# Pacing of the first expert's weight loads behind routing traffic, and deeper lookahead of the gathered sum in the combine phase

A Trainium2 kernel in raw Bass, reviewed for correctness before it was run.

## The reference

~~~python
import math
import jax
import jax.numpy as jnp
from jax import lax
import numpy as np
D_MODEL = 1024
BATCH = 1
SEQ = 1024
DEPTH = 1
CHUNK = 64
PLE_DIM = 256
EPS = 1e-6
SSM_WIDTH = D_MODEL // 2
SSM_GROUP = 16
SSM_GROUPS = SSM_WIDTH // SSM_GROUP
SSM_STATE = 64
DT_MIN = 1e-3
DT_MAX = 1e-1
N_HEADS = 8
HEAD_DIM = 64
ATTN_WIDTH = N_HEADS * HEAD_DIM
IDX_HEADS = 8
IDX_DIM = 32
TOPK_MAX = 256
Q_BLOCK = 128
ROPE_THETA = 10000.0
IN_SIZES = (SSM_WIDTH, ATTN_WIDTH, ATTN_WIDTH, ATTN_WIDTH, IDX_HEADS * IDX_DIM, IDX_DIM, IDX_HEADS, D_MODEL, D_MODEL)
IN_COLS = sum(IN_SIZES)
N_EXPERTS = 32
TOP_K = 4
D_FF = D_MODEL
SWIGLU_LIMIT = 7.0
SWIGLU_ALPHA = 1.702
kernel_name = 'hybrid_s5_dsa_moe_ple_block'
def rmsnorm(x, g):
    xf = x.astype(jnp.float32)
    y = xf * lax.rsqrt(jnp.mean(xf * xf, axis=-1, keepdims=True) + EPS)
    return (y * g.astype(jnp.float32)).astype(x.dtype)
def rope(x, pos):
    d = x.shape[-1]
    half = d // 2
    inv = ROPE_THETA ** (-jnp.arange(half, dtype=jnp.float32) * 2.0 / d)
    ang = pos.astype(jnp.float32)[:, None] * inv[None, :]
    cos = jnp.cos(ang)[:, None, :]
    sin = jnp.sin(ang)[:, None, :]
    x1 = x[..., :half].astype(jnp.float32)
    x2 = x[..., half:].astype(jnp.float32)
    out = jnp.concatenate([x1 * cos - x2 * sin, x2 * cos + x1 * sin], axis=-1)
    return out.astype(x.dtype)
def split_in(z):
    pts = np.cumsum(IN_SIZES)[:-1].tolist()
    return jnp.split(z, pts, axis=-1)
def s5_scan(u, lam_re, lam_im, log_dt, b_re, b_im, c_re, c_im, d_skip):
    f32 = jnp.float32
    lam = lax.complex(lam_re.astype(f32), lam_im.astype(f32))
    dt = jnp.exp(log_dt.astype(f32))[:, None]
    lam_bar = jnp.exp(lam * dt)
    b = lax.complex(b_re.astype(f32), b_im.astype(f32))
    b_bar = ((lam_bar - 1.0) / lam)[..., None] * b
    c = lax.complex(c_re.astype(f32), c_im.astype(f32))
    def combine(e1, e2):
        a1, s1 = e1
        a2, s2 = e2
        return a1 * a2, a2 * s1 + s2
    def per_seq(u_seq):
        bu = jnp.einsum('gph,lgh->lgp', b_bar, u_seq.astype(f32))
        a = jnp.broadcast_to(lam_bar, bu.shape)
        _, states = lax.associative_scan(combine, (a, bu), axis=0)
        return jnp.einsum('ghp,lgp->lgh', c, states).real
    y = lax.map(per_seq, u)
    y = y + d_skip.astype(f32) * u.astype(f32)
    return y.astype(u.dtype)
def dsa_attention(q, k, v, q_idx, k_idx, w_idx):
    f32 = jnp.float32
    bsz, seq = q.shape[0], q.shape[1]
    topk = min(TOPK_MAX, seq // 4)
    key_chunk = jnp.arange(seq) // CHUNK
    scale = HEAD_DIM ** -0.5
    idx_scale = (IDX_HEADS * IDX_DIM) ** -0.5
    kf = k_idx.astype(f32)
    gather = jax.vmap(lambda t, i: t[i])
    def block(start):
        q_chunk = (start + jnp.arange(Q_BLOCK)) // CHUNK
        qb = lax.dynamic_slice_in_dim(q, start, Q_BLOCK, axis=1)
        qib = lax.dynamic_slice_in_dim(q_idx, start, Q_BLOCK, axis=1).astype(f32)
        wb = lax.dynamic_slice_in_dim(w_idx, start, Q_BLOCK, axis=1).astype(f32) * idx_scale
        dots = jnp.einsum('bthd,bsd->bths', qib, kf)
        score = jnp.einsum('bth,bths->bts', wb, jax.nn.relu(dots))
        allowed = key_chunk[None, :] <= q_chunk[:, None]
        score = jnp.where(allowed[None], score, -jnp.inf)
        _, sel = lax.top_k(score, topk)
        valid = key_chunk[sel] <= q_chunk[None, :, None]
        kg = gather(k, sel)
        vg = gather(v, sel)
        logits = jnp.einsum('bthd,btjhd->bthj', qb, kg).astype(f32) * scale
        logits = jnp.where(valid[:, :, None, :], logits, -jnp.inf)
        probs = jax.nn.softmax(logits, axis=-1).astype(v.dtype)
        return jnp.einsum('bthj,btjhd->bthd', probs, vg)
    starts = jnp.arange(seq // Q_BLOCK) * Q_BLOCK
    out = lax.map(block, starts)
    return jnp.moveaxis(out, 0, 1).reshape(bsz, seq, N_HEADS * HEAD_DIM)
def moe(h, w_router, b_router, w_gate, b_gate, w_up, b_up, w_down, b_down):
    bsz, seq, d = h.shape
    t = h.reshape(-1, d)
    logits = (t @ w_router + b_router).astype(jnp.float32)
    top_val, top_idx = lax.top_k(logits, TOP_K)
    weights = jax.nn.softmax(top_val, axis=-1)
    flat_e = top_idx.reshape(-1)
    order = jnp.argsort(flat_e)
    e_sorted = flat_e[order]
    xs = t[order // TOP_K]
    sizes = jnp.bincount(flat_e, length=N_EXPERTS).astype(jnp.int32)
    g = lax.ragged_dot(xs, w_gate, sizes) + b_gate[e_sorted]
    u = lax.ragged_dot(xs, w_up, sizes) + b_up[e_sorted]
    g = jnp.minimum(g, SWIGLU_LIMIT)
    u = jnp.clip(u, -SWIGLU_LIMIT, SWIGLU_LIMIT)
    a = (u + 1.0) * (g * jax.nn.sigmoid(SWIGLU_ALPHA * g))
    ys = lax.ragged_dot(a, w_down, sizes) + b_down[e_sorted]
    inv = jnp.argsort(order)
    y = ys[inv].reshape(-1, TOP_K, d)
    out = jnp.einsum('tk,tkd->td', weights.astype(y.dtype), y)
    return out.reshape(bsz, seq, d)
def setup_inputs(seed: int = 0) -> dict:
    key = jax.random.key(seed)
    ks = iter(jax.random.split(key, 40))
    f32 = jnp.float32
    def nrm(shape, scale):
        return jax.random.normal(next(ks), shape, f32) * scale
    def gain(shape):
        return 1.0 + nrm(shape, 0.05)
    nl, G, P, H, D, E = DEPTH, SSM_GROUPS, SSM_STATE, SSM_GROUP, D_MODEL, N_EXPERTS
    x = nrm((BATCH, SEQ, D), 1.0)
    p = nrm((DEPTH, BATCH, SEQ, PLE_DIM), 1.0)
    w_in = nrm((nl, D, IN_COLS), D ** -0.5)
    b_gates = nrm((nl, 2 * D), 0.01)
    n_idx = jnp.arange(P, dtype=f32)
    lam_re = -0.5 + nrm((nl, G, P), 0.01)
    lam_im = jnp.pi * n_idx + nrm((nl, G, P), 0.01)
    log_dt = jax.random.uniform(next(ks), (nl, G), f32, math.log(DT_MIN), math.log(DT_MAX))
    b_re = nrm((nl, G, P, H), (2 * H) ** -0.5)
    b_im = nrm((nl, G, P, H), (2 * H) ** -0.5)
    c_re = nrm((nl, G, H, P), (2 * P) ** -0.5)
    c_im = nrm((nl, G, H, P), (2 * P) ** -0.5)
    d_skip = nrm((nl, G, H), 1.0)
    w_glu = nrm((nl, SSM_WIDTH, SSM_WIDTH), SSM_WIDTH ** -0.5)
    b_glu = nrm((nl, SSM_WIDTH), 0.01)
    w_ssm_br = nrm((nl, SSM_WIDTH, D), SSM_WIDTH ** -0.5)
    w_attn_br = nrm((nl, ATTN_WIDTH, D), ATTN_WIDTH ** -0.5)
    w_o = nrm((nl, D, D), D ** -0.5)
    norm_mix = gain((nl, D))
    norm_ffn = gain((nl, D))
    w_router = nrm((nl, D, E), D ** -0.5)
    b_router = nrm((nl, E), 0.01)
    w_gate = nrm((nl, E, D, D_FF), D ** -0.5)
    b_gate = nrm((nl, E, D_FF), 0.01)
    w_up = nrm((nl, E, D, D_FF), D ** -0.5)
    b_up = nrm((nl, E, D_FF), 0.01)
    w_down = nrm((nl, E, D_FF, D), D_FF ** -0.5)
    b_down = nrm((nl, E, D), 0.01)
    w_ple_gate = nrm((nl, D, D), D ** -0.5)
    w_ple_proj = nrm((nl, PLE_DIM, D), PLE_DIM ** -0.5)
    norm_final = gain((D,))
    return {'x': x, 'p': p, 'w_in': w_in, 'b_gates': b_gates, 'lam_re': lam_re, 'lam_im': lam_im,
            'log_dt': log_dt, 'b_re': b_re, 'b_im': b_im, 'c_re': c_re, 'c_im': c_im, 'd_skip': d_skip,
            'w_glu': w_glu, 'b_glu': b_glu, 'w_ssm_br': w_ssm_br, 'w_attn_br': w_attn_br, 'w_o': w_o,
            'norm_mix': norm_mix, 'norm_ffn': norm_ffn, 'w_router': w_router, 'b_router': b_router,
            'w_gate': w_gate, 'b_gate': b_gate, 'w_up': w_up, 'b_up': b_up, 'w_down': w_down,
            'b_down': b_down, 'w_ple_gate': w_ple_gate, 'w_ple_proj': w_ple_proj, 'norm_final': norm_final}
def reference(x, p, w_in, b_gates, lam_re, lam_im, log_dt, b_re, b_im, c_re, c_im, d_skip,
              w_glu, b_glu, w_ssm_br, w_attn_br, w_o, norm_mix, norm_ffn, w_router, b_router,
              w_gate, b_gate, w_up, b_up, w_down, b_down, w_ple_gate, w_ple_proj, norm_final):
    bsz, seq, _ = x.shape
    pos = jnp.arange(seq)
    r = x
    for i in range(DEPTH):
        h = rmsnorm(r, norm_mix[i])
        z = h @ w_in[i]
        u_ssm, q, k, v, q_idx, k_idx, w_idx, z_gs, z_ga = split_in(z)
        u_ssm = u_ssm.reshape(bsz, seq, SSM_GROUPS, SSM_GROUP)
        y_ssm = s5_scan(u_ssm, lam_re[i], lam_im[i], log_dt[i], b_re[i], b_im[i],
                        c_re[i], c_im[i], d_skip[i]).reshape(bsz, seq, SSM_WIDTH)
        y_ssm = jax.nn.gelu(y_ssm)
        y_ssm = y_ssm * jax.nn.sigmoid(y_ssm @ w_glu[i] + b_glu[i])
        br_ssm = y_ssm @ w_ssm_br[i]
        q = rope(q.reshape(bsz, seq, N_HEADS, HEAD_DIM), pos)
        k = rope(k.reshape(bsz, seq, N_HEADS, HEAD_DIM), pos)
        v = v.reshape(bsz, seq, N_HEADS, HEAD_DIM)
        q_idx = rope(q_idx.reshape(bsz, seq, IDX_HEADS, IDX_DIM), pos)
        k_idx = rope(k_idx[:, :, None, :], pos)[:, :, 0, :]
        y_attn = dsa_attention(q, k, v, q_idx, k_idx, w_idx)
        br_attn = y_attn @ w_attn_br[i]
        g_ssm = jax.nn.sigmoid(z_gs + b_gates[i, :D_MODEL])
        g_attn = jax.nn.sigmoid(z_ga + b_gates[i, D_MODEL:])
        r = r + (g_ssm * br_ssm + g_attn * br_attn) @ w_o[i]
        h2 = rmsnorm(r, norm_ffn[i])
        r = r + moe(h2, w_router[i], b_router[i], w_gate[i], b_gate[i], w_up[i], b_up[i],
                    w_down[i], b_down[i])
        r = r + jax.nn.sigmoid(r @ w_ple_gate[i]) * (p[i] @ w_ple_proj[i])
    return rmsnorm(r, norm_final)
_drawn_inputs = setup_inputs
def setup_inputs(seed=0):
    import zlib
    import numpy as np
    out = dict(_drawn_inputs(seed))
    spreads = {}
    factors = {'b_gates': 6.444,
     'lam_re': 200.0,
     'b_glu': 16.857,
     'b_gate': 8.0,
     'b_up': 8.0,
     'b_down': 8.0,
     'lam_im': 22.232,
     'log_dt': 26.392,
     'b_re': 21.949,
     'b_im': 26.712,
     'c_re': 24.987,
     'c_im': 27.548}
    for name, (base, spread) in spreads.items():
        noise = np.random.default_rng([zlib.crc32(name.encode()), seed]).standard_normal(out[name].shape)
        drawn = base * np.exp(spread * noise) if base else spread * noise
        out[name] = jnp.asarray(drawn.astype(out[name].dtype))
    for name, factor in factors.items():
        out[name] = (out[name] * factor).astype(out[name].dtype)
    return out
~~~

## The kernel before

This version passed the check below.

Parts that the change does not touch are left out, as marked.

~~~python
import math
from contextlib import ExitStack
from types import SimpleNamespace
import numpy as np
import concourse.bass as bass
from concourse import mybir
F32 = mybir.dt.float32
BF16 = mybir.dt.bfloat16
U32 = mybir.dt.uint32
I32 = mybir.dt.int32
ALU = mybir.AluOpType
ACT = mybir.ActivationFunctionType
AX = mybir.AxisListType
P = 128
D = 1024
SEQ = 1024
EPS = 1e-6
KC = D // P
TT = SEQ // P
HALF = 512
GROUPS, GCH, STATE = 32, 16, 64
SSM = GROUPS * GCH
PAIRS = GROUPS // 2
STEP = P // GCH
CHUNKS = SEQ // STEP
HEADS, HD = 8, 64
AW = HEADS * HD
IH, ID = 8, 32
TOPK = 256
PLE = 256
EXPERTS, TOP = 32, 4
FF = 1024
SWIGLU_LIMIT = 7.0
C_U, C_Q, C_K, C_V = 0, SSM, SSM + AW, SSM + 2 * AW
C_QI = SSM + 3 * AW
C_KI = C_QI + IH * ID
C_WI = C_KI + ID
C_GS = C_WI + IH
C_GA = C_GS + D
NI = IH * ID + ID + IH
NEG = -1e30
MAGIC = 12582912.0
# ... lines 43 to 47 left out
def own_sem(nc, sems, name):
    sems.append(nc.alloc_semaphore(name))
# ... lines 50 to 68 left out
def norm_and_ssm(nc, I, S, hT, y2T, psb, const):
    ctx, sems = ExitStack(), []
    with ctx:
        sb = lambda n, s, d=F32: ctx.enter_context(nc.sbuf_tensor("a_" + n, s, d))
# ... lines 73 to 102 left out
        ssq_done, rstd_done, h_done = sem("ssq"), sem("rstd"), sem("h")
        x_in, w_in_, par_in = [sem(f"x_in{i}") for i in range(TT)], sem("w_in"), sem("par_in")
        lam_in, b_in, c_in = sem("lam_in"), sem("b_in"), sem("c_in")
        dve_step, act_step = sem("dve_step"), sem("act_step")
# ... lines 107 to 124 left out
        def _(sp):
# ... lines 126 to 131 left out
            for i in range(TT):
                sp.dma_start(x_all[:, i, :], I["x"][0, i * P:(i + 1) * P, :]).then_inc(x_in[i], 16)
            sp.dma_start(w_u[:, :, :], I["w_in"][0][:, C_U:C_U + SSM].rearrange("(k p) n -> p k n", p=P)).then_inc(w_in_, 16)
            for b in range(4):
# ... lines 136 to 168 left out
        def _(act):
# ... lines 170 to 180 left out
            for i in range(TT):
                act.wait_ge(x_in[i], 16)
                nc.scalar.activation(u_grp[:, 0:D // CHUNKS, :].rearrange("p g c -> p (g c)"), x_all[:, i, :], ACT.Square, accum_out=ssq[:, 0, i:i + 1]).then_inc(ssq_done, 1)
                act.wait_ge(ssq_done, i + 1)
# ... lines 185 to 481 left out
def attention(nc, I, S, hT, y2T, oT, psb, const):
    ctx, sems = ExitStack(), []
    with ctx:
        sb = lambda n, s, d=F32: ctx.enter_context(nc.sbuf_tensor("b_" + n, s, d))
# ... lines 486 to 491 left out
        VP = 3 * HD
# ... lines 493 to 516 left out
        N_QK = 2 * TT
# ... lines 518 to 706 left out
        def _(pe):
# ... lines 708 to 733 left out
            for n in range(N_QK + TT + 2):
                kind, t = 1 + n // TT, n % TT
                if n < N_QK + TT:
                    if t == 0:
                        pe.wait_ge(w_in_[kind % 2], 16 * (kind // 2 + 1))
                    if 4 <= n < N_QK + 4:
                        pe.wait_ge(raw_done, n - 3)
                    elif n >= N_QK + 4:
                        pe.wait_ge(v_used, n - 3 - N_QK)
                    for k in range(KC):
# ... lines 744 to 776 left out
            for p, a in enumerate(passes):
# ... lines 778 to 780 left out
                for n in range(-a.depth, a.n + 1):
# ... lines 782 to 791 left out
                    if 0 <= n < a.n:
                        i, h = a.heads[n]
                        pe.wait_ge(a.e_done, n + 1)
                        if a.depth == 2 and n >= 1:
                            pe.wait_ge(a.pt_act, n)
                            pe.wait_ge(a.pt_dve, n)
                        elif a.depth > 2 and n >= 2:
                            pe.wait_ge(a.pt_act, n - 1)
                        for b in range(i + 1):
# ... lines 801 to 837 left out
NT = 208
WIDTHS = (128, 136, 144, 160, NT)
NT2 = NT - P
ITEMS = (SEQ * TOP + EXPERTS * (NT - 1)) // NT
LIST = -(-((ITEMS + 1) * NT) // P) * P
REC = 4
NO_ROW = SEQ * TOP
# ... lines 845 to 852 left out
def route_buffers(space):
# ... lines 854 to 865 left out
    R = SimpleNamespace()
    R.logits = sb("logits", [P, TT, EXPERTS])
    R.tri16, R.ones16 = sb("tri16", [P, P], BF16), sb("ones16", [P, P], BF16)
    R.iota_e, R.iota_w = sb("iota_e", [P, EXPERTS]), sb("iota_w", [P, 1])
    R.rec = sb("rec", [P, TT, TOP, REC])
    R.v8, R.i8 = sb("v8", [P, TT, 8]), sb("i8", [P, TT, 8], U32)
    R.i4f = sb("i4f", [P, TT, TOP])
    R.wts, R.wsum = sb("wts", [P, TT, TOP]), sb("wsum", [P, 2, TT])
    R.hot = sb("hot", [P, TOP, TT, EXPERTS])
    R.hsum, R.hsum16 = sb("hsum", [P, TT, EXPERTS]), sb("hsum16", [P, TT, EXPERTS], BF16)
    R.place, R.picked = sb("place", [P, TT, EXPERTS]), sb("picked", [P, TT, EXPERTS])
    R.cnt = sb("cnt", [P, 9, EXPERTS])
    R.slot_f, R.slot_u = sb("slot_f", [P, TOP, TT]), sb("slot_u", [P, TOP, TT], U32)
    R.item_e, R.cls, R.item_i = sb("item_e", [P, 1]), sb("cls", [P, 1]), sb("item_i", [P, 2], I32)
    return R
def mix_and_route(nc, I, S, oT, mixT, R, bias_all, psb, const):
    ctx, sems = ExitStack(), []
    with ctx:
        sb = lambda n, s, d=F32: ctx.enter_context(nc.sbuf_tensor("c_" + n, s, d))
# ... lines 885 to 905 left out
        gm_in = [sem(f"gm_in{s}") for s in range(2)]
        x_in = [sem(f"x_in{s}") for s in range(2)]
        br_ready, mix_done = sem("br_ready"), sem("mix_done")
        o_ready, r1_done, sq_done, h2_done = sem("o_ready"), sem("r1_done"), sem("sq_done"), sem("h2_done")
# ... lines 910 to 915 left out
        def _(sp):
# ... lines 917 to 926 left out
            for i in range(TT + 1):
                if i < TT:
                    if i >= 2:
                        sp.wait_ge(r1_done, i - 1)
                    sp.dma_start(x_t[:, i % 2, :], I["x"][0, i * P:(i + 1) * P, :]).then_inc(x_in[i % 2], 16)
                if i >= 1:
                    rows = slice((i - 1) * P, i * P)
# ... lines 934 to 939 left out
        def _(pool):
# ... lines 941 to 949 left out
            pool.dma_start(S["list"].rearrange("(p n) r -> p n r", p=P), empty[:, :, :]).then_inc(list_clear, 16)
            g.iota(rec[:, :, :, 0].bitcast(U32), pattern=[[P, TT], [0, TOP]], base=0, channel_multiplier=1).then_inc(pool_step, 1)
            g.iota(rec[:, :, :, 1].bitcast(U32), pattern=[[P * TOP, TT], [1, TOP]], base=0, channel_multiplier=TOP).then_inc(pool_step, 1)
            pool.wait_ge(list_clear, 16)
        @block.scalar
# ... lines 955 to 976 left out
        def _(dve):
# ... lines 978 to 989 left out
            for i in range(TT + 1):
                if i < TT:
                    dve.wait_ge(x_in[i % 2], 16 * (i // 2 + 1))
                    dve.wait_ge(o_ready, i + 1)
                    if i >= 2:
# ... lines 995 to 1006 left out
        @block.tensor
        def _(pe):
            mm = nc.tensor.matmul
            pe.wait_ge(b_in, 48)
            for j in range(6):
                last = nc.tensor.transpose(psb[4 + j // 2][:, (j % 2) * P:(j % 2 + 1) * P], b_nat[:, j, :], ident)
            last.then_inc(bt_ready, 1)
            pe.wait_ge(w_in_, 16)
            for m in range(2 * KC):
                b, t = m // 2, m % 2
                if m >= 4:
                    pe.wait_ge(mix_done, m - 3)
                for k in range(4):
                    last = mm(psb[m % 4][:, :], w_ab[:, k, b * P:(b + 1) * P], oT[:, k, t * HALF:(t + 1) * HALF], start=k == 0, stop=k == 3)
                last.then_inc(br_ready, 1)
            pe.wait_ge(wo_in, 16)
            pe.wait_ge(mix_done, 2 * KC)
            pe.wait_ge(par_in, 64)
            for i in range(TT + 2):
                if i < TT:
                    if i >= 2:
                        pe.wait_ge(r1_done, i - 1)
                    for b in range(2):
                        for k in range(KC):
                            last = mm(psb[2 * (i % 2) + b][:, :], mixT[:, k, i * P:(i + 1) * P], w_o[:, k, b * HALF:(b + 1) * HALF], start=k == 0, stop=k == KC - 1)
                    last.then_inc(o_ready, 1)
                if 1 <= i <= TT:
                    pe.wait_ge(h2_done, i)
                    for b in range(2):
                        if i >= 2:
                            pe.wait_ge(ht_used, 2 * (i - 2) + b + 1)
                        for k in range(4):
                            last = nc.tensor.transpose(psb[4 + b][:, k * P:(k + 1) * P], h2[:, (i - 1) % 2, (4 * b + k) * P:(4 * b + k + 1) * P], ident)
                        last.then_inc(ht_ready, 1)
                if i >= 2:
                    n = i - 2
                    pe.wait_ge(ht_used, 2 * n + 2)
                    if n >= 2:
                        pe.wait_ge(lg_done, n - 1)
                    for k in range(KC):
                        last = mm(psb[6 + n % 2][:, 0:EXPERTS], h2T[:, n % 2, k, :], w_r[:, k, :], start=k == 0, stop=k == KC - 1)
                    last.then_inc(lg_ready, 1)
    clear_sems(nc, sems)
CW = 256
NCW = D // CW
def experts(nc, I, S, R, items_sb, class_sb, bias_all, psb, const):
    ctx, sems = ExitStack(), []
    with ctx:
        sb = lambda n, s, d=F32: ctx.enter_context(nc.sbuf_tensor("d_" + n, s, d))
        sem = lambda n: own_sem(nc, sems, "d_" + n)
        w_g, w_u, w_d = (sb(n, [P, NCW, KC, CW]) for n in ("w_g", "w_u", "w_d"))
        x_rows, x_rows2 = sb("x_rows", [P, D]), sb("x_rows2", [NT2, D])
        xT = sb("xT", [P, KC, NT])
        aT = sb("aT", [P, KC, NT])
        yT = sb("yT", [P, 2, NT])
        y_rows, y_rows2 = sb("y_rows", [P, D]), sb("y_rows2", [NT2, D])
        g_sb, s_sb, u_sb = sb("g_sb", [P, 2, NT]), sb("s_sb", [P, 2, NT]), sb("u_sb", [P, 2, NT])
        nxt, nxt2 = sb("nxt", [P, REC]), sb("nxt2", [NT2, REC])
        cur, cur2 = sb("cur", [P, REC]), sb("cur2", [NT2, REC])
        b_nxt, b_cur = sb("b_nxt", [P, 3, KC]), sb("b_cur", [P, 3, KC])
        e_sb = sb("e_sb", [1, 1], I32)
        PK = PLE // P
        w_proj = sb("w_proj", [P, PK, D])
        p_all = sb("p_all", [P, TT, PLE])
        pT = sb("pT", [P, 2, PK, P])
        pp = sb("pp", [P, 2, D])
        ident = const["ident"]
        sh_done, e_done, routed = sem("sh_done"), sem("e_done"), sem("routed")
        hs_done, pos_ready, slots_done, items_done = sem("hs_done"), sem("pos_ready"), sem("slots_done"), sem("items_done")
        list_out, item_out, item_back = sem("list_out"), sem("item_out"), sem("item_back")
        ple_in, p_ready, pt_done, pp_ready, pp_done = (sem(n) for n in ("ple_in", "p_ready", "pt_done", "pp_ready", "pp_done"))
        pp_out = [sem(f"pp_out{s}") for s in range(2)]
        wg_in, wu_in, wd_in = ([sem(f"{n}{c}") for c in range(NCW)] for n in ("wg_in", "wu_in", "wd_in"))
        e_in, b_in, list_in, x_in, x2_in, y_out = (sem(n) for n in ("e_in", "b_in", "list_in", "x_in", "x2_in", "y_out"))
        dve_step = sem("dve_step")
        rows_clear = sem("rows_clear")
        sp_held, pool_held = sem("sp_held"), sem("pool_held")
        cur_ready, gu_ready, g_done, gu_read, s_done, a_done = (sem(n) for n in ("cur_ready", "gu_ready", "g_done", "gu_read", "s_done", "a_done"))
        xt_ready, xt_used, yd_ready, yt_done, yr_ready, yr_done = (sem(n) for n in ("xt_ready", "xt_used", "yd_ready", "yt_done", "yr_ready", "yr_done"))
        block = ctx.enter_context(nc.Block())
        def held(eng, own):
            eng.sem_inc(own, 1)
        XB = (7, 5, 6, 4)
        XR = [(k, k + 2) for k in range(0, KC, 2)]
        most = ITEMS
        def loop(eng, body):
            n = eng.value_load(items_sb[0:1, 0:1], min_val=2, max_val=most)
            body(0, True)
            with eng.Fori(1, n) as w:
                body(w, False)
        @block.sync
        def _(sp):
            def expert_of(w):
                sp.dma_start(e_sb[:, :], S["items"][0:1, bass.ds(w, 1)]).then_inc(e_in, 16)
                sp.wait_ge(e_in, 16 * (w + 1))
                held(sp, sp_held)
                return sp.value_load(e_sb[0:1, 0:1], min_val=0, max_val=EXPERTS - 1)
            def body(w, first):
                e = expert_of(w)
                if not first:
                    sp.wait_ge(cur_ready, w)
                sp.dma_start(b_nxt[:, :, :], bias_all[:, bass.ds(e, 1), :, :].rearrange("p a j b -> p (a j) b")).then_inc(b_in, 16)
                for c in range(NCW):
                    if not first:
                        sp.wait_ge(gu_ready, 2 * KC // 2 * w - KC + 2 * c + 2)
                    for t, name, s in ((w_g, "w_gate", wg_in), (w_u, "w_up", wu_in)):
                        sp.dma_start(t[:, c], I[name][0][bass.ds(e, 1), :, c * CW:(c + 1) * CW]
                                     .rearrange("a (k p) n -> p (a k) n", p=P)).then_inc(s[c], 16)
                for c in range(NCW):
                    if not first:
                        sp.wait_ge(yd_ready, KC * w - KC + 2 * c + 2)
                    sp.dma_start(w_d[:, c], I["w_down"][0][bass.ds(e, 1), :, c * CW:(c + 1) * CW]
                                 .rearrange("a (k p) n -> p (a k) n", p=P)).then_inc(wd_in[c], 16)
            sp.dma_start(p_all[:, :, :], I["p"][0, 0].rearrange("(t p) n -> p t n", p=P)).then_inc(ple_in, 16)
            sp.dma_start(w_proj[:, :, :], I["w_ple_proj"][0].rearrange("(k p) n -> p k n", p=P)).then_inc(ple_in, 16)
            sp.wait_ge(items_done, 1)
            with nc.allow_non_contiguous_dma(reason="512 bytes"):
                sp.dma_start(S["items"].rearrange("c n -> n c"), R.item_i[:, :]).then_inc(item_out, 16)
            sp.wait_ge(item_out, 16)
            sp.dma_start(class_sb[:, :], S["items"][1:2, :]).then_inc(item_back, 16)
            sp.wait_ge(item_back, 16)
            held(sp, sp_held)
            loop(sp, body)
            for s in range(2):
                sp.wait_ge(pp_out[s], 16 * (TT // 2))
        @block.gpsimd
        def _(pool):
            def fetch(w):
                pool.dma_start(nxt[:, :], S["list"][bass.ds(w * NT, P), :]).then_inc(list_in, 16)
                pool.dma_start(nxt2[:, :], S["list"][bass.ds(w * NT + P, NT2), :]).then_inc(list_in, 16)
                pool.wait_ge(list_in, 32 * (w + 1))
                held(pool, pool_held)
                for t, n, s in ((x_rows, nxt, x_in), (x_rows2, nxt2, x2_in)):
                    nc.gpsimd.indirect_dma_start(out=t[:, :], out_offset=None, in_=S["h2"],
                                                 in_offset=bass.IndirectOffsetOnAxis(ap=n[:, 0:1].bitcast(U32), axis=0),
                                                 bounds_check=SEQ - 1, oob_is_err=False).then_inc(s, 16)
            def body(w, first):
                pool.wait_ge(cur_ready, w + 1)
                pool.wait_ge(xt_ready, len(XR) * (w + 1))
                fetch(w + 1)
                pool.wait_ge(yr_done, 4 * w + 4)
                held(pool, pool_held)
                for t, n in ((y_rows, cur), (y_rows2, cur2)):
                    nc.gpsimd.indirect_dma_start(out=S["ys"], out_offset=bass.IndirectOffsetOnAxis(ap=n[:, 1:2].bitcast(U32), axis=0),
                                                 in_=t[:, :], in_offset=None, bounds_check=NO_ROW - 1, oob_is_err=False).then_inc(y_out, 16)
                pool.wait_ge(y_out, 32 * (w + 1))
            nc.gpsimd.memset(x_rows[:, :], 0.0).then_inc(rows_clear, 1)
            nc.gpsimd.memset(x_rows2[:, :], 0.0).then_inc(rows_clear, 1)
            pool.wait_ge(rows_clear, 2)
            pool.wait_ge(slots_done, 1)
            for k in range(TOP):
                for i in range(TT):
                    nc.gpsimd.indirect_dma_start(out=S["list"], out_offset=bass.IndirectOffsetOnAxis(ap=R.slot_u[:, k, i:i + 1], axis=0),
                                         in_=R.rec[:, i, k, :], in_offset=None).then_inc(list_out, 16)
            pool.wait_ge(list_out, 16 * TOP * TT)
            pool.wait_ge(items_done, 1)
            fetch(0)
            loop(pool, body)
            pool.wait_ge(list_in, 32)
        @block.scalar
        def _(act):
            def turned_rows(w):
                for r, (k0, k1) in enumerate(XR):
                    act.wait_ge(xt_ready, len(XR) * w + r + 1)
                    nc.scalar.copy(xT[:, k0:k1, :], psb[XB[r]][:, 0:(k1 - k0) * NT].rearrange("p (k n) -> p k n", n=NT)).then_inc(xt_used, 1)
            def body(w, first):
                for b in range(KC):
                    act.wait_ge(g_done, KC * w + b + 1)
                    if b >= 2:
                        act.wait_ge(a_done, KC * w + b - 1)
                    elif not first:
                        act.wait_ge(a_done, KC * w + b - 1)
                    nc.scalar.activation(s_sb[:, b % 2, :], g_sb[:, b % 2, :], ACT.Sigmoid, scale=1.702).then_inc(s_done, 1)
                turned_rows(w + 1)
                for b in range(KC + 1):
                    if b < KC:
                        act.wait_ge(yd_ready, KC * w + b + 1)
                        if b >= 2 and b % 2 == 0:
                            act.wait_ge(yr_ready, 4 * w + b // 2)
                        nc.scalar.activation(yT[:, b % 2, :], psb[3 + b % 2][:, 0:NT], ACT.Identity,
                                             bias=b_cur[:, 2, b:b + 1]).then_inc(yt_done, 1)
                    if b >= 2 and b % 2 == 0:
                        r = b // 2 - 1
                        act.wait_ge(yr_ready, 4 * w + r + 1)
                        src = psb[5 + r % 2]
                        cols = slice(r * 2 * P, (r + 1) * 2 * P)
                        nc.scalar.activation(y_rows[:, cols], src[:, 0:2 * P], ACT.Copy, scale=cur[:, 2:3])
                        nc.scalar.activation(y_rows2[:, cols], src[0:NT2, 2 * P:4 * P], ACT.Copy, scale=cur2[:, 2:3]).then_inc(yr_done, 1)
            act.wait_ge(sh_done, 1)
            nc.scalar.activation(R.wts[:, :, :], R.wts[:, :, :], ACT.Exp).then_inc(e_done, 1)
            for i in range(TT):
                act.wait_ge(p_ready, i + 1)
                nc.scalar.copy(pT[:, i % 2], psb[2 + i % 2][:, 0:PLE].rearrange("p (b n) -> p b n", b=PK)).then_inc(pt_done, 1)
                if i >= 2:
                    act.wait_ge(pp_out[i % 2], 16 * (i // 2))
                for b in range(2):
                    act.wait_ge(pp_ready, 2 * i + b + 1)
                    nc.scalar.copy(pp[:, i % 2, b * HALF:(b + 1) * HALF], psb[4 + b][:, :]).then_inc(pp_done, 1)
                act.wait_ge(pp_done, 2 * i + 2)
                act.dma_start(S["pp"][i * P:(i + 1) * P, :], pp[:, i % 2, :]).then_inc(pp_out[i % 2], 16)
            act.wait_ge(items_done, 1)
            turned_rows(0)
            loop(act, body)
        @block.vector
        def _(dve):
            v = nc.vector
            def body(w, first):
                dve.wait_ge(list_in, 32 * (w + 1))
                dve.wait_ge(b_in, 16 * (w + 1))
                if not first:
                    dve.wait_ge(y_out, 32 * w)
                    dve.wait_ge(yr_done, 4 * w)
                v.tensor_copy(cur[:, :].bitcast(U32), nxt[:, :].bitcast(U32))
                v.tensor_copy(cur2[:, :].bitcast(U32), nxt2[:, :].bitcast(U32))
                v.tensor_copy(b_cur[:, :, :], b_nxt[:, :, :]).then_inc(cur_ready, 1)
                dve.wait_ge(cur_ready, w + 1)
                for b in range(KC + 1):
# ... lines 1224 to 1242 left out
            for i in range(TT):
                o.go(v.max_index(R.i8[:, i, :], R.v8[:, i, :], R.logits[:, i, :]))
            o.tell(v.tensor_tensor(R.wts[:, :, :], R.v8[:, :, 0:TOP], R.v8[:, :, 0:1].broadcast_to([P, TT, TOP]), ALU.subtract), sh_done)
            o.wait()
            o.then(v.tensor_copy(R.i4f[:, :, :], R.i8[:, :, 0:TOP]))
            shape = [P, TT, EXPERTS]
            for k in range(TOP):
                o.go(v.tensor_tensor(R.hot[:, k], R.iota_e[:, :].unsqueeze(1).broadcast_to(shape), R.i4f[:, :, k:k + 1].broadcast_to(shape), ALU.is_equal))
            o.wait()
# ... lines 1252 to 1256 left out
            o.then(v.reciprocal(R.wsum[:, 1, :], R.wsum[:, 0, :]))
            o.then(v.tensor_tensor(R.rec[:, :, :, 2], R.wts[:, :, :], R.wsum[:, 1, :].unsqueeze(2).broadcast_to([P, TT, TOP]), ALU.mult))
            dve.wait_ge(pos_ready, 1)
            COUNT, ITEMS_OF, ONE, END, FIRST, CLASS, SHARE, REST, EDGE = range(9)
# ... lines 1261 to 1279 left out
            for n in range(1, -(-SEQ // NT)):
# ... lines 1281 to 1283 left out
                o.then(v.tensor_tensor(R.place[:, :, :], R.place[:, :, :], R.picked[:, :, :], ALU.add))
            for k in range(TOP):
                o.then(v.tensor_tensor(R.picked[:, :, :], R.hot[:, k], R.place[:, :, :], ALU.mult))
                o.then(v.tensor_reduce(R.slot_f[:, k, :], R.picked[:, :, :], AX.X, ALU.add))
# ... lines 1288 to 1299 left out
        def _(pe):
            mm, tr = nc.tensor.matmul, nc.tensor.transpose
            def turn_rows(w):
                pe.wait_ge(x_in, 16 * (w + 1))
                pe.wait_ge(x2_in, 16 * (w + 1))
                if not isinstance(w, int):
                    pe.wait_ge(yr_done, 4 * (w - 1))
# ... lines 1307 to 1357 left out
            pe.wait_ge(hs_done, 1)
            for i in range(TT):
                for j in range(i + 1):
                    mm(psb[0][:, i * EXPERTS:(i + 1) * EXPERTS], (R.tri16 if j == i else R.ones16)[:, :], R.hsum16[:, j, :], start=j == 0, stop=j == i)
            for j in range(TT):
                last = mm(psb[1][:, 0:EXPERTS], R.ones16[:, :], R.hsum16[:, j, :], start=j == 0, stop=j == TT - 1)
            last.then_inc(pos_ready, 1)
            pe.wait_ge(ple_in, 32)
            for i in range(TT + 1):
                if i < TT:
                    if i >= 2:
                        pe.wait_ge(pt_done, i - 1)
                    for k in range(PK):
                        last = tr(psb[2 + i % 2][:, k * P:(k + 1) * P], p_all[:, i, k * P:(k + 1) * P], ident)
                    last.then_inc(p_ready, 1)
                if i >= 1:
                    n = i - 1
                    pe.wait_ge(pt_done, n + 1)
                    for b in range(2):
                        if n >= 1:
                            pe.wait_ge(pp_done, 2 * n + b - 1)
                        for k in range(PK):
                            last = mm(psb[4 + b][:, :], pT[:, n % 2, k, :], w_proj[:, k, b * HALF:(b + 1) * HALF], start=k == 0, stop=k == PK - 1)
                        last.then_inc(pp_ready, 1)
            pe.wait_ge(pp_done, 2 * TT)
            pe.wait_ge(slots_done, 1)
            pe.wait_ge(item_back, 16)
            turn_rows(0)
            pe.reg_load(width_reg, class_sb[0:1, 0:1])
            loop(pe, body)
    clear_sems(nc, sems)
def combine(nc, I, S, out, psb, const):
    ctx, sems = ExitStack(), []
    with ctx:
        sb = lambda n, s, d=F32: ctx.enter_context(nc.sbuf_tensor("e_" + n, s, d))
        sem = lambda n: own_sem(nc, sems, "e_" + n)
        w_gate = sb("w_gate", [P, KC, D])
        gain = sb("gain", [P, D])
        NB = 4
        ys = sb("ys", [P, NB, TOP, D])
        r = sb("r", [P, NB, D])
        pp = sb("pp", [P, NB, D])
        part = sb("part", [P, D])
        rT = sb("rT", [P, 2, KC, P])
        gate = sb("gate", [P, 2, D])
        sq = sb("sq", [P, D])
        ssq = sb("ssq", [P, 3, TT])
        res = sb("res", [P, 2, D])
        ident = const["ident"]
        w_in_, gain_in = sem("w_in"), sem("gain_in")
        t_in = [sem(f"t_in{s}") for s in range(NB)]
        outs = [sem(f"outs{s}") for s in range(2)]
        dve_step = sem("dve_step")
        r2_done, t_ready, t_used, g_ready, g_done, r3_done, sq_done, res_done = (
            sem(n) for n in ("r2_done", "t_ready", "t_used", "g_ready", "g_done", "r3_done", "sq_done", "res_done"))
        block = ctx.enter_context(nc.Block())
        @block.sync
        def _(sp):
            def load(i):
                rows, s = slice(i * P, (i + 1) * P), i % NB
                sp.dma_start(ys[:, s], S["ys"][i * P * TOP:(i + 1) * P * TOP, :].rearrange("(p k) d -> p k d", k=TOP)).then_inc(t_in[s], 16)
                sp.dma_start(r[:, s, :], S["r1"][rows, :]).then_inc(t_in[s], 16)
                sp.dma_start(pp[:, s, :], S["pp"][rows, :]).then_inc(t_in[s], 16)
            load(0)
            sp.dma_start(w_gate[:, :, :], I["w_ple_gate"][0].rearrange("(k p) n -> p k n", p=P)).then_inc(w_in_, 16)
            for i in range(1, NB):
                load(i)
            for i in range(TT):
                sp.wait_ge(res_done, i + 1)
                if i + NB < TT:
                    load(i + NB)
                sp.dma_start(out[0, i * P:(i + 1) * P, :], res[:, i % 2, :]).then_inc(outs[i % 2], 16)
            for s in range(2):
                sp.wait_ge(outs[s], 16 * (TT // 2))
        @block.scalar
        def _(act):
            act.dma_start(gain[:, :], I["norm_final"].unsqueeze(0).broadcast_to([P, D])).then_inc(gain_in, 16)
            def turned(i):
                for b in range(2):
                    act.wait_ge(t_ready, 2 * i + b + 1)
                    nc.scalar.copy(rT[:, i % 2, 4 * b:4 * b + 4, :], psb[b][:, :].rearrange("p (b n) -> p b n", b=4)).then_inc(t_used, 1)
            turned(0)
            for i in range(TT):
                if i + 1 < TT:
                    turned(i + 1)
                for b in range(2):
                    act.wait_ge(g_ready, 2 * i + b + 1)
                    nc.scalar.activation(gate[:, i % 2, b * HALF:(b + 1) * HALF], psb[2 + 2 * (i % 2) + b][:, :], ACT.Sigmoid).then_inc(g_done, 1)
                act.wait_ge(r3_done, i + 1)
                if i:
                    act.wait_ge(sq_done, i)
                nc.scalar.activation(sq[:, :], r[:, i % NB, :], ACT.Square, accum_out=ssq[:, 0, i:i + 1]).then_inc(sq_done, 1)
        @block.vector
        def _(dve):
            v = nc.vector
            o = Order(dve, dve_step)
            def gather_sum(i):
                s = i % NB
                dve.wait_ge(t_in[s], 48 * (i // NB + 1))
                o.go(v.tensor_tensor(part[:, :], ys[:, s, 0, :], ys[:, s, 1, :], ALU.add))
                o.then(v.tensor_tensor(r[:, s, :], r[:, s, :], ys[:, s, 2, :], ALU.add))
                o.go(v.tensor_tensor(part[:, :], part[:, :], ys[:, s, 3, :], ALU.add))
                o.wait()
                o.tell(v.tensor_tensor(r[:, s, :], r[:, s, :], part[:, :], ALU.add), r2_done)
            gather_sum(0)
            dve.wait_ge(gain_in, 16)
            for i in range(TT):
                s = i % 2
                if i + 1 < TT:
                    gather_sum(i + 1)
                for b in range(2):
                    cols = slice(b * HALF, (b + 1) * HALF)
                    dve.wait_ge(g_done, 2 * i + b + 1)
                    o.then(v.tensor_tensor(gate[:, s, cols], gate[:, s, cols], pp[:, i % NB, cols], ALU.mult))
                o.tell(v.tensor_tensor(r[:, i % NB, :], r[:, i % NB, :], gate[:, s, :], ALU.add), r3_done)
                dve.wait_ge(sq_done, i + 1)
                one = lambda n: ssq[:, n, i:i + 1]
                o.then(v.tensor_scalar(one(0), one(0), 1.0 / D, EPS, ALU.mult, ALU.add))
                rsqrt(v, o, one(1), one(0), one(2))
                if i >= 2:
                    dve.wait_ge(outs[s], 16 * (i // 2))
                o.tell(v.scalar_tensor_tensor(res[:, s, :], r[:, i % NB, :], one(1), gain[:, :], ALU.mult, ALU.mult), res_done)
        @block.tensor
        def _(pe):
            mm = nc.tensor.matmul
            def turn(i):
                s = i % NB
                pe.wait_ge(r2_done, i + 1)
                for b in range(2):
                    if i:
                        pe.wait_ge(t_used, 2 * (i - 1) + b + 1)
                    for k in range(4 * b, 4 * b + 4):
                        last = nc.tensor.transpose(psb[b][:, k % 4 * P:(k % 4 + 1) * P], r[:, s, k * P:(k + 1) * P], ident)
                    last.then_inc(t_ready, 1)
            turn(0)
            for i in range(TT):
                s = i % 2
                if i == 0:
                    pe.wait_ge(w_in_, 16)
                if i + 1 < TT:
                    turn(i + 1)
                pe.wait_ge(t_used, 2 * i + 2)
                for b in range(2):
                    cols = slice(b * HALF, (b + 1) * HALF)
                    if i >= 2:
                        pe.wait_ge(g_done, 2 * (i - 2) + b + 1)
                    for k in range(KC):
                        last = mm(psb[2 + 2 * (i % 2) + b][:, :], rT[:, s, k, :], w_gate[:, k, cols], start=k == 0, stop=k == KC - 1)
                    last.then_inc(g_ready, 1)
    clear_sems(nc, sems)
def build(nc, I, out):
    ctx = ExitStack()
    with ctx:
        sb = lambda n, s, d=F32: ctx.enter_context(nc.sbuf_tensor(n, s, d))
        dram = lambda n, s, d=F32: nc.dram_tensor("s_" + n, s, d, kind="Internal").ap()
        S = {"u": dram("u", (SSM, STEP, CHUNKS)), "y": dram("y", (SSM, STEP, CHUNKS)), "k": dram("k", (GROUPS, GCH, P)),
             "mix_s": dram("mix_s", (KC, P, SEQ)), "gate_a": dram("gate_a", (KC, P, SEQ)),
             "r1": dram("r1", (SEQ, D)), "h2": dram("h2", (SEQ, D)), "list": dram("list", (LIST, REC)), "items": dram("items", (2, P), I32),
             "pp": dram("pp", (SEQ, D)), "ys": dram("ys", (SEQ * TOP, D))}
        psb = Banks(ctx.enter_context(nc.psum_tensor("banks", [P, 8 * HALF], F32)))
        ident = sb("ident", [P, P])
        const = {"ident": ident[:, :]}
        items_sb, class_sb = sb("items_sb", [1, 1], I32), sb("class_sb", [1, P], I32)
        bias_all = sb("bias_all", [P, EXPERTS, 3, KC])
        y2T = sb("y2T", [P, 4, SEQ])
        mixer = ExitStack()
        with mixer:
            hT = mixer.enter_context(nc.sbuf_tensor("hT", [P, KC, SEQ], F32))
            norm_and_ssm(nc, I, S, hT, y2T, psb, const)
            attention(nc, I, S, hT, y2T, y2T, psb, const)
            R = route_buffers(y2T[:, :, :])
            mix_and_route(nc, I, S, y2T, hT, R, bias_all, psb, const)
        experts(nc, I, S, R, items_sb, class_sb, bias_all, psb, const)
        combine(nc, I, S, out, psb, const)
_INS = ['x', 'p', 'w_in', 'b_gates', 'lam_re', 'lam_im', 'log_dt', 'b_re', 'b_im', 'c_re', 'c_im', 'd_skip', 'w_glu', 'b_glu',
        'w_ssm_br', 'w_attn_br', 'w_o', 'norm_mix', 'norm_ffn', 'w_router', 'b_router', 'w_gate', 'b_gate', 'w_up', 'b_up',
        'w_down', 'b_down', 'w_ple_gate', 'w_ple_proj', 'norm_final']
def _tables():
    def rope(width):
        inv = (np.float32(10000.0) ** (-np.arange(width // 2, dtype=np.float32) * np.float32(2.0) / np.float32(width))).astype(np.float32)
        ang = np.arange(SEQ, dtype=np.float32)[:, None] * inv[None, :]
        return np.cos(ang).astype(np.float32), np.sin(ang).astype(np.float32)
    (c1, s1), (c2, s2) = rope(HD), rope(ID)
    return {"t_ident": np.eye(P, dtype=np.float32), "t_cos": np.concatenate([c1, c2], 1), "t_sin": np.concatenate([s1, s2], 1),
            "t_tri": np.triu(np.ones((P, P), np.float32), 1)}
def kernel(**inputs):
    import numpy as _np
    import concourse.bacc as _bacc
    from concourse import mybir as _mybir
    from concourse.bass_utils import run_bass_kernel_spmd as _run
    nc = _bacc.Bacc("TRN2", target_bir_lowering=False, num_devices=1)
    arrays = {n: _np.ascontiguousarray(inputs[n]) for n in _INS} | _tables()
    ins = {n: nc.dram_tensor(n, a.shape, _mybir.dt.from_np(a.dtype), kind="ExternalInput").ap() for n, a in arrays.items()}
    out = nc.dram_tensor("out", (1, SEQ, D), _mybir.dt.float32, kind="ExternalOutput").ap()
    build(nc, ins, out)
    r = _run(nc, [arrays], core_ids=[0])
    return r.results[0]["out"]
~~~

## The change

On the first trip of the expert loop nothing holds back the weight loads, so about 12 MB of bulk transfers compete with the small routing-list scatters and the first row gather. The change releases the gate and up chunks in step with the scatters' progress on `list_out`, and holds the down weights until the first rows have arrived. In the combine phase VectorE now sums the four expert rows two tiles ahead rather than one, using the four load slots already there, so that TensorE finds its next tile ready earlier.

~~~diff
--- before.py
+++ after.py
@@ -1108,14 +1108,19 @@
                 sp.dma_start(b_nxt[:, :, :], bias_all[:, bass.ds(e, 1), :, :].rearrange("p a j b -> p (a j) b")).then_inc(b_in, 16)
                 for c in range(NCW):
                     if not first:
                         sp.wait_ge(gu_ready, 2 * KC // 2 * w - KC + 2 * c + 2)
+                    elif c:
+                        sp.wait_ge(list_out, 16 * c * TOP * TT // NCW)
                     for t, name, s in ((w_g, "w_gate", wg_in), (w_u, "w_up", wu_in)):
                         sp.dma_start(t[:, c], I[name][0][bass.ds(e, 1), :, c * CW:(c + 1) * CW]
                                      .rearrange("a (k p) n -> p (a k) n", p=P)).then_inc(s[c], 16)
                 for c in range(NCW):
                     if not first:
                         sp.wait_ge(yd_ready, KC * w - KC + 2 * c + 2)
+                    elif c == 0:
+                        sp.wait_ge(x_in, 16)
+                        sp.wait_ge(x2_in, 16)
                     sp.dma_start(w_d[:, c], I["w_down"][0][bass.ds(e, 1), :, c * CW:(c + 1) * CW]
                                  .rearrange("a (k p) n -> p (a k) n", p=P)).then_inc(wd_in[c], 16)
             sp.dma_start(p_all[:, :, :], I["p"][0, 0].rearrange("(t p) n -> p t n", p=P)).then_inc(ple_in, 16)
             sp.dma_start(w_proj[:, :, :], I["w_ple_proj"][0].rearrange("(k p) n -> p k n", p=P)).then_inc(ple_in, 16)
@@ -1459,13 +1464,14 @@
                 o.go(v.tensor_tensor(part[:, :], part[:, :], ys[:, s, 3, :], ALU.add))
                 o.wait()
                 o.tell(v.tensor_tensor(r[:, s, :], r[:, s, :], part[:, :], ALU.add), r2_done)
             gather_sum(0)
+            gather_sum(1)
             dve.wait_ge(gain_in, 16)
             for i in range(TT):
                 s = i % 2
-                if i + 1 < TT:
-                    gather_sum(i + 1)
+                if i + 2 < TT:
+                    gather_sum(i + 2)
                 for b in range(2):
                     cols = slice(b * HALF, (b + 1) * HALF)
                     dve.wait_ge(g_done, 2 * i + b + 1)
                     o.then(v.tensor_tensor(gate[:, s, cols], gate[:, s, cols], pp[:, i % NB, cols], ALU.mult))
~~~

## The check

The check is the build for the chip, then a run in the instruction-level simulator with its race detector on. The run must end, and the outputs must be finite and agree with the reference within bounds. The ways it can end:

A. it passes
B. a data race: two accesses to the same memory (SBUF, PSUM or DRAM) that nothing orders, a PSUM bank conflict among them
C. a semaphore race: a wait that different increments can meet, or an increment or clear that is not ordered with a wait and can change what the wait sees
D. deadlock or hang: instructions wait on each other for ever, whether the build finds the cycle, the simulator stops, or the run times out
E. NaN or inf turns up in an output or on the way
F. wrong values: finite, but they differ from the reference by more than the check allows
G. a read of memory that was never written or still holds another tile's data, or an access out of bounds
H. the build refuses the kernel: no space, an operand or instruction that the hardware rules do not allow, or a check of the builder such as low-precision accumulation
I. the chip stops the program with an error

## The review, before the run

**1. `list_out` waits on SP (least trusted).** The new line is `sp.wait_ge(list_out, 16 * c * TOP * TT // NCW)`. With TOP=4, TT=8 and NCW=4, the thresholds are 128, 256 and 384 for c = 1, 2, 3.

The producers are 32 `indirect_dma_start` calls on Pool, each with `.then_inc(list_out, 16)`. They are issued back to back with no wait between them. Until now the only wait was Pool's `pool.wait_ge(list_out, 16 * TOP * TT)`, which is 512. That is the full total, so only one set of increments can meet it.

A wait at 128 is different. Up to 32 transfers are in flight on one semaphore, and any eight of them, or partial counts from more, can reach 128. The Trainium skill's page "DMA: Bandwidth & Descriptors" says that transfers on one engine are not ordered in completion. It also says that an intermediate count on a shared semaphore does not identify which transfers landed.

SP uses the wait only for pacing and reads nothing from `S["list"]`, so no data depends on it. The semaphore itself is still indeterminate at that wait, and a detector that checks waits against unordered increments can object without any data conflict.

The visible code avoids this shape elsewhere. `x_in` in the first phase has one semaphore per tile. `wg_in`, `wu_in` and `wd_in` have one per chunk. `t_in`, `outs` and `pp_out` have one per slot. Shared DMA semaphores such as `ple_in`, `list_in` and `y_out` are waited on only at the total of everything issued.

SP will probably reach c = 1 during the scatters. It needs only `items_done` and a few short transfers first, while Pool issues 32 software-generated ones.

**2. `x_in` and `x2_in` waits on SP.** `fetch(0)` puts one 16 on each. The next increments come from `fetch(1)`, after `pool.wait_ge(xt_ready, len(XR) * (w + 1))`. That needs TensorE to have waited for 16 on both. The first increment is therefore always complete before the second is issued, and a wait for 16 is determinate.

**3. Deadlock in the first trip.** Pool's scatters need `slots_done`; `fetch(0)` needs the full `list_out` and `items_done`. Neither needs SP's weights. SP issues the `b_nxt` load before the new waits, so `cur_ready` can advance. TensorE can transpose the first rows without `w_d`. No cycle found.

**4. Weight buffers.** The first-trip waits only delay loads. The expressions for later trips are unchanged, and each chunk still gives 16 per trip on its own semaphore. No new overwrite.

**5. Combine slots.** At trip i, `gather_sum(i + 2)` needs `load(i + 2)`. SP issues that load after `res_done` reaches i-1, which trip i-2 supplies. For i=2 that is `load(4)` after `res_done` 1. No cycle. Tiles i, i+1 and i+2 occupy three different slots of NB=4.

`t_in[s]` reaches 48 per use, matching `48 * (i // NB + 1)`. Its next group is issued only after that tile's `res_done`, so these waits see a full total.

**6. `part` and `r`.** `part` is a single buffer touched only by VectorE. The next gather overwrites it after the previous `o.tell` has read it, and `o.tell` itself waits for that reader. `gather_sum(0)` followed by `gather_sum(1)` already had this order; `gain_in` adds nothing between them. The later `r += gate` is ordered behind TensorE's reads through `t_used`, `g_ready` and `g_done`.

**7. Counts, banks and numerics.** There are still eight `gather_sum` calls in tile order, so `r2_done` still means tile i at i+1. PSUM use and the `rT` parity are unchanged. Arithmetic, shapes and dtypes do not change, and there is no new allocation.

Everything closes except item 1. It is harmless to values, but it is a partial wait on a semaphore with many unordered increments.

Chances: A 30%, B 3%, C 60%, D 3%, E 0.5%, F 1%, G 1%, H 1%, I 0.5%.

Forecast: C.

## The result

The version failed with a semaphore race.

~~~text
SemaphoreRace: SP (I-12769) waits for semaphore $107 d_list_out >= 128, which can be met by Pool (I-7941) (incremented it to 16), Pool (I-7944) (incremented it to 32), Pool (I-7947) (incremented it to 48), Pool (I-7950) (incremented it to 64), Pool (I-7953) (incremented it to 80), Pool (I-7956) (incremented it to 96), Pool (I-7959) (incremented it to 112), Pool (I-7962) (incremented it to 128) and also by Pool (I-7992) (incremented it to 288), Pool (I-7995) (incremented it to 304), Pool (I-7998) (incremented it to 320), Pool (I-8001) (incremented it to 336), Pool (I-8004) (incremented it to 352), Pool (I-8007) (incremented it to 368), Pool (I-8010) (incremented it to 384), Pool (I-8013) (incremented it to 400): on hardware the wait may pass after either.
~~~

## The repair

A later version passed the same check. Against the failing version:

~~~diff
--- before.py
+++ after.py
@@ -1067,19 +1067,20 @@
         e_sb = sb("e_sb", [1, 1], I32)
         PK = PLE // P
         w_proj = sb("w_proj", [P, PK, D])
         p_all = sb("p_all", [P, TT, PLE])
         pT = sb("pT", [P, 2, PK, P])
         pp = sb("pp", [P, 2, D])
         ident = const["ident"]
         sh_done, e_done, routed = sem("sh_done"), sem("e_done"), sem("routed")
         hs_done, pos_ready, slots_done, items_done = sem("hs_done"), sem("pos_ready"), sem("slots_done"), sem("items_done")
-        list_out, item_out, item_back = sem("list_out"), sem("item_out"), sem("item_back")
+        list_out = [sem(f"list_out{k}") for k in range(TOP)]
+        item_out, item_back = sem("item_out"), sem("item_back")
         ple_in, p_ready, pt_done, pp_ready, pp_done = (sem(n) for n in ("ple_in", "p_ready", "pt_done", "pp_ready", "pp_done"))
         pp_out = [sem(f"pp_out{s}") for s in range(2)]
         wg_in, wu_in, wd_in = ([sem(f"{n}{c}") for c in range(NCW)] for n in ("wg_in", "wu_in", "wd_in"))
         e_in, b_in, list_in, x_in, x2_in, y_out = (sem(n) for n in ("e_in", "b_in", "list_in", "x_in", "x2_in", "y_out"))
         dve_step = sem("dve_step")
         rows_clear = sem("rows_clear")
         sp_held, pool_held = sem("sp_held"), sem("pool_held")
         cur_ready, gu_ready, g_done, gu_read, s_done, a_done = (sem(n) for n in ("cur_ready", "gu_ready", "g_done", "gu_read", "s_done", "a_done"))
         xt_ready, xt_used, yd_ready, yt_done, yr_ready, yr_done = (sem(n) for n in ("xt_ready", "xt_used", "yd_ready", "yt_done", "yr_ready", "yr_done"))
@@ -1104,19 +1105,19 @@
             def body(w, first):
                 e = expert_of(w)
                 if not first:
                     sp.wait_ge(cur_ready, w)
                 sp.dma_start(b_nxt[:, :, :], bias_all[:, bass.ds(e, 1), :, :].rearrange("p a j b -> p (a j) b")).then_inc(b_in, 16)
                 for c in range(NCW):
                     if not first:
                         sp.wait_ge(gu_ready, 2 * KC // 2 * w - KC + 2 * c + 2)
                     elif c:
-                        sp.wait_ge(list_out, 16 * c * TOP * TT // NCW)
+                        sp.wait_ge(list_out[c - 1], 16 * TT)
                     for t, name, s in ((w_g, "w_gate", wg_in), (w_u, "w_up", wu_in)):
                         sp.dma_start(t[:, c], I[name][0][bass.ds(e, 1), :, c * CW:(c + 1) * CW]
                                      .rearrange("a (k p) n -> p (a k) n", p=P)).then_inc(s[c], 16)
                 for c in range(NCW):
                     if not first:
                         sp.wait_ge(yd_ready, KC * w - KC + 2 * c + 2)
                     elif c == 0:
                         sp.wait_ge(x_in, 16)
                         sp.wait_ge(x2_in, 16)
@@ -1156,20 +1157,21 @@
                                                  in_=t[:, :], in_offset=None, bounds_check=NO_ROW - 1, oob_is_err=False).then_inc(y_out, 16)
                 pool.wait_ge(y_out, 32 * (w + 1))
             nc.gpsimd.memset(x_rows[:, :], 0.0).then_inc(rows_clear, 1)
             nc.gpsimd.memset(x_rows2[:, :], 0.0).then_inc(rows_clear, 1)
             pool.wait_ge(rows_clear, 2)
             pool.wait_ge(slots_done, 1)
             for k in range(TOP):
                 for i in range(TT):
                     nc.gpsimd.indirect_dma_start(out=S["list"], out_offset=bass.IndirectOffsetOnAxis(ap=R.slot_u[:, k, i:i + 1], axis=0),
-                                         in_=R.rec[:, i, k, :], in_offset=None).then_inc(list_out, 16)
-            pool.wait_ge(list_out, 16 * TOP * TT)
+                                         in_=R.rec[:, i, k, :], in_offset=None).then_inc(list_out[k], 16)
+            for k in range(TOP):
+                pool.wait_ge(list_out[k], 16 * TT)
             pool.wait_ge(items_done, 1)
             fetch(0)
             loop(pool, body)
             pool.wait_ge(list_in, 32)
         @block.scalar
         def _(act):
             def turned_rows(w):
                 for r, (k0, k1) in enumerate(XR):
                     act.wait_ge(xt_ready, len(XR) * w + r + 1)
~~~

## Why

**The fault.** The change makes SP wait in the middle of a run of increments on one shared semaphore:

`sp.wait_ge(list_out, 16 * c * TOP * TT // NCW)`

With TOP=4, TT=8 and NCW=4 this is 128, 256 and 384 for c = 1, 2, 3. The increments come from the Pool loop over `k` and `i`. It issues 4 × 8 = 32 scatters, each ending in `.then_inc(list_out, 16)`, with no wait between them. The total is 512.

A wait at 128 needs eight completions' worth of counts, and 32 transfers may supply them. Nothing in the loop makes the second scatter complete after the first. Program order on Pool fixes only the order in which they are issued.

**How the message comes about.** The tool names two groups that can each satisfy `d_list_out >= 128`:

- The first group brings the count to 16, 32, … 128. These are increments 1 to 8, the whole of `k = 0`.
- The second brings it to 288, 304, … 400. As 288 / 16 = 18 and 400 / 16 = 25, these are increments 18 to 25. Counted through the loop, they run from `k = 2, i = 1` to `k = 3, i = 0`.

Each group holds eight increments of 16, which is 128. The values in the brackets are what the count would be in issue order. If the second group lands first, its eight increments alone satisfy the wait.

The old code did not have this problem. Its only wait was `pool.wait_ge(list_out, 16 * TOP * TT)`, which is 512. All 32 increments are needed to reach that, so no other subset can meet it.

The tool reports the first wait only. The waits at 256 and 384 have the same form, since 16 or 24 of the 32 scatters satisfy them. No message about them is shown.

**The repair.** `list_out` becomes one semaphore per `k`, and each scatter signals `.then_inc(list_out[k], 16)`. SP waits with `sp.wait_ge(list_out[c - 1], 16 * TT)`. That is 8 × 16 = 128, the whole of what is ever put on that semaphore, so only one set of increments can meet it.

Pool's single wait becomes four, one per `k`, each at 128. They keep `fetch(0)` starting after all 32 scatters. They are not what removes SP's ambiguity.

This is a cure, not a way of quieting the check. The thresholds still step through the scatters in the same quarters, and passing one now means that a named group of eight has landed. The separate line for `item_out, item_back` is only the split of the old declaration.

**What is cleared.** The repaired version still has the `x_in` and `x2_in` waits and both combine-phase edits, and it passed. Those parts therefore did not need changing.

**What stays open.** The evidence does not show why the tool chose increments 18 to 25 as the rival group, nor whether the pacing gained any time. A smaller alternative, dropping the `elif c:` wait and keeping the rest, would leave the first-trip gate and up loads unpaced, as before; not run.

## On a chip

The wait could pass early on a chip, since the Trainium skill's page "DMA: Bandwidth & Descriptors" says that an intermediate count on a shared semaphore does not tell which transfers landed. In this kernel that should harm only the pacing: SP reads nothing of `S["list"]` behind the wait, Pool still waits for 512 before `fetch(0)`, and the earlier version issued the same loads with no such wait and passed. This rests on that page, the code and the earlier pass; no run on a chip is shown.

## The review in hindsight

The review was right, and item 1 decided it. It worked out the thresholds as 128, 256 and 384, counted 32 unordered increments of 16, and stated that "any eight of them, or partial counts from more, can reach 128". It also saw that a wait with no data behind it can still be rejected, and that the old wait at 512 was safe because it was the total. The tool's message names two such groups of eight.

One supporting claim is too broad: "Shared DMA semaphores such as `ple_in`, `list_in` and `y_out` are waited on only at the total of everything issued." Pool's closing `pool.wait_ge(list_in, 32)` comes after at least `fetch(0)` and `fetch(1)`, so at least 64 has been issued by then. That wait is harmless for another reason: `fetch` itself already waited for `32 * (w + 1)` before Pool went on. The forecast does not depend on the claim.

## What to carry to other kernels

When a change adds a wait on a semaphore that several DMAs in flight share, compare the threshold with the total issued by the time the wait can pass. If it is below the total and nothing orders the increments, different subsets can meet it, and the check can reject it, as here, even when the wait only paces traffic and guards no data. Give each group that is to be waited for its own semaphore and wait for that group's full count. Adding a wait for part of a count that was waited for only in full is a change to the meaning of the semaphore, not a tuning step.
